# A change to a kernel

A Trainium2 kernel in raw Bass. Each change is traced through the code before it is run; then its result is given, and at the end why.

## The inputs

From the reference program:

~~~python
D_MODEL = 1024
BATCH = 1
SEQ = 256
DEPTH = 2
HEAD_DIM = 64
A_WIDTH = D_MODEL // 2
A_HEADS = A_WIDTH // HEAD_DIM
CHUNK = 128
B_WIDTH = D_MODEL // 2
CONV_WIDTH = 31
IN_WIDTH = 2 * A_WIDTH + 2 * B_WIDTH
ATTN_HEADS = D_MODEL // HEAD_DIM
DILATED_PATTERNS = ((128, 1), (512, 4), (2048, 16))
BLOCK = 128
ROPE_THETA = 10000.0
D_FF = 2816
FFN_CONV_WIDTH = 3
EPS = 1e-6
NEG = -1e30
DEPTH_2 = 1
N_BRANCH = 3
BRANCH_WIDTH = 512
SSM_HEADS = 8
SSM_HEAD_DIM = 64
SSM_INNER = 512
SSM_GROUPS = 2
SSM_STATE = 128
SSM_CONV = 4
SSD_CHUNK = 128
SSM_XBC = SSM_INNER + 2 * SSM_GROUPS * SSM_STATE
SB_HEADS = 4
SB_HEAD_DIM = 128
SB_INNER = 512
SB_BLOCK = 128
GDN_HEADS = 4
GDN_HEAD_DIM = 128
GDN_INNER = 512
GDN_CONV = 4
GDN_CHUNK = 64
MOE_GROUPS = 4
EXPERTS_PER_GROUP = 8
N_EXPERTS = 32
MOE_TOP_K = 2
EXPERT_FF = 512
MOE_BLOCK = 128
IN_SPLITS = (SSM_INNER, SSM_XBC, SSM_HEADS, 3 * SB_INNER, 3 * GDN_INNER, GDN_HEADS, GDN_HEADS, GDN_INNER, N_BRANCH * D_MODEL)
def setup_inputs(seed=0):
    out = dict(first_inputs(seed))
    for name, value in second_inputs(seed + 1).items():
        if name != "x":
            out[name + "_2"] = value
    return out
def setup_inputs(seed=0):
    import zlib
    import numpy as np
    out = dict(_drawn_inputs(seed))
    spreads = {}
    factors = {'even_b_in': 2.859,
     'even_v_ln_g': 6.631,
     'even_v_ln_b': 7.511,
     'even_b_s': 4.526,
     'even_conv_ln_g': 4.176,
     'even_conv_ln_b': 5.17,
     'odd_norm_g': 6.122,
     'ffn_norm_g': 2.906,
     'ffn_conv_b': 2.672,
     'norm_mix_2': 7.35,
     'norm_ffn_2': 6.083,
     'ssm_conv_b_2': 32.589,
     'ssm_d_2': 64.0,
     'ssm_norm_2': 29.573,
     'sb_q_norm_2': 8.0,
     'sb_k_norm_2': 8.0,
     'gdn_norm_2': 8.0,
     'b_group_2': 64.0,
     'b_router_2': 8.0}
    for name, (base, spread) in spreads.items():
        noise = np.random.default_rng([zlib.crc32(name.encode()), seed]).standard_normal(out[name].shape)
        drawn = base * np.exp(spread * noise) if base else spread * noise
        out[name] = jnp.asarray(drawn.astype(out[name].dtype))
    for name, factor in factors.items():
        out[name] = (out[name] * factor).astype(out[name].dtype)
    return out
~~~

## The kernel

This version passes the check below. Parts that the changes do not touch are left out, as marked.

~~~python
from contextlib import ExitStack
import numpy as np
import concourse.bass as bass
from concourse import mybir
F32 = mybir.dt.float32
F32R = mybir.dt.float32r
I32 = mybir.dt.int32
ALU = mybir.AluOpType
ACT = mybir.ActivationFunctionType
AX = mybir.AxisListType.X
ds = bass.ds
P = 128
T = 256
NT = T // P
D = 1024
KD = D // P
# ... lines 17 to 25 left out
RING = 4
ADA0 = 24
E = 32
EG = 4
# ... lines 30 to 35 stand in the diff
QKV1 = OUT0 + KD + 3 * KF
ADA1 = QKV1 + 3 * KD
OUT1 = ADA1 + 48 - ADA0
BLOCK2 = OUT1 + KD + 3 * KF
# ... lines 40 to 58 left out
def const_arrays():
# ... lines 60 to 78 left out
    out = {
        "eps": np.full((P, 1), EPS), "one": np.ones((P, 1)), "ones": np.ones((P, P)),
        "ident": j == t, "mean512": np.full((P, P), 1.0 / HALF),
# ... lines 82 to 87 left out
        "iota": np.tile(np.arange(P) % SLOTS, (P, 1)), "iota_e": np.tile(np.arange(E), (P, 1)),
# ... lines 89 to 103 left out
    def __call__(self, sem, k=1):
# ... lines 105 to 108 left out
class Arena:
    def __init__(self, tensor, size):
        self.t, self.at, self.size = tensor, 0, size
    def take(self, n):
        self.at += n
        assert self.at <= self.size, self.at
        return self.t[:, self.at - n:self.at]
def program(nc, A, out):
    cols, ncols = col_layout()
    consts = const_arrays()
    ctx = ExitStack()
    with ctx:
        def sb(name, shape, dt=F32):
            return ctx.enter_context(nc.sbuf_tensor(name, shape, dt))
        def sem(name):
            return ctx.enter_context(nc.semaphore(name))
        x = sb("x", [P, KD, T])
        h = sb("h", [P, KD, T])
        sq = sb("sq", [P, KD, T])
        rs = sb("rs", [P, 4, T])
        cat = sb("cat", [P, KD, T])
        ring = sb("ring", [P, RING, D])
        colp = sb("colp", [P, ncols])
        nconst = sum(v.shape[1] for v in consts.values())
        cst = sb("cst", [P, nconst])
        rows = sb("rows", [P, NROWS])
        mod = sb("mod", [P, 48])
# ... lines 136 to 141 stand in the diff
            K[name] = cst[:, at:at + v.shape[1]]
            at += v.shape[1]
        def col(name, i=0, n=1):
            a = cols[name][0] + i
# ... lines 146 to 149 left out
        with ExitStack() as first_block:
            def sb1(name, shape, dt=F32, stack=first_block):
                return stack.enter_context(nc.sbuf_tensor(name, shape, dt))
            w_hi, w_lo = sb1("w_hi", [P, RING, D], F32R), sb1("w_lo", [P, RING, D], F32R)
            r_hi, r_lo = sb1("r_hi", [P, KD, T], F32R), sb1("r_lo", [P, KD, T], F32R)
            with ExitStack() as mixers:
                MIXERS = 14016
                mixers_t = sb1("mixers", [P, MIXERS], stack=mixers)
# ... lines 158 to 164 stand in the diff
        consts_loaded = sem("consts_loaded")
        extra_loaded = sem("extra_loaded")
        panel_loaded = [sem(f"panel_loaded{b}") for b in range(RING)]
        panel_done = sem("panel_done")
# ... lines 169 to 180 left out
        dve_step = sem("dve_step")
# ... lines 182 to 206 left out
        mod_copied = sem("mod_copied")
        stored = sem("stored")
        events = {}
        def ev(name):
# ... lines 211 to 217 stand in the diff
            ap = (of or S2).take(n)
            names = "abcd"[:len(shape)]
            return ap if len(shape) == 1 else ap.rearrange(
                f"p ({' '.join(names)}) -> p {' '.join(names)}", **{k: s for k, s in zip(names[1:], shape[1:])})
        xb = buf(8, T)
        zs = buf(KH, T)
        gq = buf(12, T)
        gg = buf(KH, T)
        sq_kv = buf(12, T)
        ybr = buf(12, T)
        spin, spl, spe = buf(NT, 12), buf(NT, 12), buf(NT, 12)
        adt = buf(NT, 12)
        beta, beta_in, eg, beg, kdec = (buf(NT, 4) for _ in range(5))
        ea = buf(12)
        cums = buf(NT, 24)
        mdec, mdif, gdif = buf(NT, 8), buf(NT, 8), buf(NT, 4)
        qn = buf(1)
        g_kt, g_vt, g_er, g_kb, g_qd, g_dec, g_mt, g_at, g_d, g_dt, g_w, g_ml, g_r2 = (buf(4, T) for _ in range(13))
        g_s = buf(4, P)
        mark = S2.at
        m_xt, m_bt, m_xdd, m_g = buf(NT, HALF), buf(T), buf(HALF), buf(2, T)
        m_er, m_cd, m_h = buf(8, P), buf(8, P), buf(HALF)
        m_seg = cat
        S2.at = mark
        b_vt, b_l, b_lb, b_nk = buf(NT, HALF), buf(4, 3 * P), buf(4, 3 * P), buf(4, 3 * P)
        merged = cat
        BRANCHES = (0, 2, 1)
        gates8, gtmp = xb, zs[:, 0, :]
        gated = sem("gated")
# ... lines 247 to 269 stand in the diff
            def done(self, j=0, it=None, per=RING):
                self.eng.wait_ge(panel_done, self.n + j + 1 if it is None else it * per + (self.n + j + 1))
                return (self.n + j) % RING
# ... lines 273 to 286 left out
        def wait_split(eng, n, it=None):
# ... lines 288 to 291 left out
        a = Arena(mixers_t, MIXERS)
# ... lines 293 to 302 left out
        a = Arena(mixers_t, MIXERS)
# ... lines 304 to 307 left out
        vt1 = a.take(NT * D).rearrange("p (c f) -> p c f", c=NT)
# ... lines 309 to 314 left out
        r1 = a.take(2 * HEADS)
        block = ctx.enter_context(nc.Block())
        def statbank(n):
# ... lines 318 to 323 stand in the diff
        def _(sp):
            seen = Seen()
            n_panels = [0]
            panels_seen = Panels(sp)
            def load_panel(j=None, it=None, per=RING):
                n = n_panels[0] + (j or 0)
                slot = n % RING
# ... lines 331 to 336 left out
                if it is None:
                    src = A["panels"][n, :, :]
                else:
                    src = A["panels"][ds(it * per + n, 1), :, :].rearrange("o p k -> p (o k)")
                sp.dma_start(ring[:, slot, :], src).then_inc(panel_loaded[slot], 16)
# ... lines 342 to 346 left out
            def load_loop(count):
                with sp.Fori(0, count // RING) as it:
# ... lines 349 to 351 left out
            sp.dma_start(x[:, :, :], A["x"]).then_inc(consts_loaded, 16)
            early = 2 + P
            sp.dma_start(cst[:, 0:early], A["consts"][:, 0:early]).then_inc(consts_loaded, 16)
            sp.dma_start(colp[:, :], A["cols"]).then_inc(consts_loaded, 16)
            load_panels(4)
            sp.dma_start(cst[:, early:], A["consts"][:, early:]).then_inc(extra_loaded, 16)
            sp.dma_start(rows[:, :], A["rows"].partition_broadcast(P)).then_inc(extra_loaded, 16)
            sp.dma_start(ws0[:, :, :], A["even_w_s"]).then_inc(extra_loaded, 16)
            sp.dma_start(wsmall[:, :, :], A["w_small"]).then_inc(extra_loaded, 16)
# ... lines 361 to 382 left out
            def load_expert(e, s, before=None):
                if before is not None:
                    sp.wait_ge(M["C"], before)
                for part, dst in ((0, e_wg), (1, e_wu)):
                    sp.dma_start(dst[:, s, :, :].rearrange("p k f -> p (k f)"),
                                 A["experts"][e, part, :, :].rearrange("e p f -> p (e f)")).then_inc(M[f"gu_loaded{s}"], 16)
                if before is not None:
                    sp.wait_ge(M["E"], before)
                sp.dma_start(e_wd[:, s, :, :].rearrange("p k f -> p (k f)"),
                             A["experts"][e, 2, :, :].rearrange("e p f -> p (e f)")).then_inc(M[f"d_loaded{s}"], 16)
            for s in range(2):
                load_expert(slice(s, s + 1), s)
            with sp.Fori(1, E // 2) as it:
                for s in range(2):
                    load_expert(ds(it * 2 + s, 1), s, it * 2 + (s - 1))
            sp.wait_ge(M["flag"], 1)
            more = sp.value_load(flag_i[0:1, 0:1], min_val=0, max_val=1)
            with sp.If(more == 1):
                for p in range(1, PASSES):
                    with sp.Fori(0, E // 2) as it:
                        for s in range(2):
                            load_expert(ds(it * 2 + s, 1), s, it * 2 + (s - 1 + p * E))
            for half in range(2):
                sp.wait_ge(ev("x_out"), 4 * half + 4)
                sp.dma_start(out[:, 4 * half:4 * half + 4, :], x[:, 4 * half:4 * half + 4, :]).then_inc(stored, 16)
            sp.wait_ge(stored, 32)
        @block.tensor
        def _(pe):
# ... lines 411 to 417 left out
            def bank(b, it=None, per=1, later=0):
# ... lines 419 to 427 left out
            def split_matmul(o, w, r, start, stop):
                slot, c = w
                pe.matmul(o, w_hi[:, slot, c], r[0], start=start, stop=False, skip_group_check=True)
                pe.matmul(o, w_hi[:, slot, c], r[1], start=False, stop=False, skip_group_check=True)
                return pe.matmul(o, w_lo[:, slot, c], r[0], start=False, stop=stop, skip_group_check=True)
            def split_linear(b, first=False):
                for i in range(KD):
                    if first:
                        pe.wait_ge(h_ready, seen(h_ready))
                    mm = split_matmul(lin[b][:, 0:T], (b, slice(i * P, (i + 1) * P)), (r_hi[:, i, :], r_lo[:, i, :]),
# ... lines 438 to 446 left out
            def linear(rhs, count, k=KD, first=False):
                for m in range(count):
                    b = split_panel() if rhs is None else panel()
                    bank(b)
# ... lines 451 to 486 left out
            def ffn():
                for j in range(4):
                    b = split_panel(j)
                    bank(b)
                    split_linear(b, first=j == 0)
                with pe.Fori(1, KF // 2) as it:
# ... lines 493 to 649 left out
            def turned(dst, pairs, event):
                for i, s in enumerate(pairs):
                    mm = pe.transpose(dst[:, i * P:(i + 1) * P], s, K["ident"])
                mm.then_inc(event, 1)
# ... lines 654 to 672 left out
            for g in range(2):
                for c in range(NT):
                    mm = pe.matmul(statbank(1)[:, g * T + c * P:g * T + (c + 1) * P], xb[:, 4 + g, c * P:(c + 1) * P],
# ... lines 676 to 712 left out
            for c in range(NT):
                turned(mixbank(c), [gq[:, 4 + j, c * P:(c + 1) * P] for j in range(4)], ev("g_kt_turned"))
            for c in range(NT):
                pe.wait_ge(ev("g_kt_copied"), c + 1)
                turned(mixbank(c), [gq[:, 8 + j, c * P:(c + 1) * P] for j in range(4)], ev("g_vt_turned"))
            spread(stat, lambda i, c: beta[:, c, i:i + 1], K["ident"]).then_inc(ev("g_beta_ready"), 1)
# ... lines 719 to 737 left out
            for i in range(4):
                for c in range(NT):
                    mm = pe.transpose(stat[:, i, c * P:(c + 1) * P], g_mt[:, i, c * P:(c + 1) * P], K["ident"])
# ... lines 741 to 743 left out
            blocks = [(i, slice(c * P, (c + 1) * P)) for i in range(4) for c in range(NT)]
# ... lines 745 to 772 left out
            for ch in range(4):
                c, o = ch // 2, 64 * (ch % 2)
                s = slice(ch * 64, ch * 64 + 64)
# ... lines 776 to 802 left out
            for c in range(NT):
                turned(mixbank(c), [sq_kv[:, 8 + j, c * P:(c + 1) * P] for j in range(4)], ev("b_vt_turned"))
# ... lines 805 to 807 left out
            def bbank(i):
                return mixbank(i) if i < 2 else statbank(i)
# ... lines 810 to 836 left out
            for c in range(NT):
                for i in range(KD):
                    if c == 0:
                        pe.wait_ge(h_ready, seen(h_ready))
                    mm = pe.matmul(mixbank(0)[:, c * 36:(c + 1) * 36], h[:, i, c * P:(c + 1) * P], wsmall[:, i, 16:52],
                                   start=i == 0, stop=i == KD - 1, skip_group_check=True)
            mm.then_inc(ev("logits_ready"), 1)
            panels.settled()
# ... lines 845 to 853 stand in the diff
            pe.matmul(mixbank(0)[:, E:2 * E], K["ones"], assign[:, 0, :], start=False, stop=True, skip_group_check=True)
            pe.matmul(mixbank(0)[:, 2 * E:3 * E], K["ones"], assign[:, 0, :], start=True, stop=False, skip_group_check=True)
# ... lines 856 to 871 stand in the diff
                        m = half * 4 + j
                        mm = pe.matmul(lin[m // 2][:, (m % 2) * T:(m % 2 + 1) * T], e_yb[64 * half:64 * half + 64, j * P:(j + 1) * P],
# ... lines 874 to 934 stand in the diff
        @block.scalar
        def _(act):
            seen = Seen()
            panels = Panels(act)
            def norm(src, tiles, groups=1, width=D):
# ... lines 940 to 942 left out
            def split_hi(upto):
                for n in range(next_split[0], upto):
                    next_split[0] = n + 1
                    if is_split(n):
                        act.wait_ge(panel_loaded[n % RING], 16 * (n // RING + 1))
                        act.wait_ge(panel_done, n - RING + 1)
                        act.activation(w_hi[:, n % RING, :], ring[:, n % RING, :], ACT.Copy).then_inc(w_hi_ready, 1)
            def split_hi_loop(n, it):
                act.wait_ge(panel_loaded[n % RING], it * 16 + 16 * (n // RING + 1))
                act.wait_ge(panel_done, it * RING + (n - RING + 1))
                act.activation(w_hi[:, n % RING, :], ring[:, n % RING, :], ACT.Copy).then_inc(w_hi_ready, 1)
            def stream_norm(first=False, down=False):
# ... lines 955 to 967 left out
                norm_rest(1, D)
# ... lines 969 to 976 left out
            def take(dst, func=ACT.Copy, **kw):
                b = panels.done()
                act.activation(dst, lin[b][:, 0:T], func, **kw).then_inc(bank_free[b], 1)
# ... lines 980 to 982 left out
            def tap0(dst, b, w, bias):
                act.activation(dst, lin[b][:, 0:T], ACT.Identity, bias=bias, scale=w).then_inc(tap0_done, 1)
            def ffn(l):
# ... lines 986 to 988 left out
                with act.Fori(0, KF // 2) as it:
                    for j in range(4):
# ... lines 991 to 994 left out
                        tap0(ub[:, j, :], b, colp[:, ds(it * 2 + (w2 + tile), 1)], colp[:, ds(it * 2 + (cb + tile), 1)])
# ... lines 996 to 1002 left out
                with act.Fori(0, 4) as it:
# ... lines 1004 to 1017 left out
            with act.Fori(0, ADA0 // 4) as it:
                for j in range(4):
                    b = panels.done(j, it)
                    act.activation(modraw[:, ds(it * 4 + j, 1), :].rearrange("p n c -> p (n c)"), lin[b][:, 0:32], ACT.Copy)\
# ... lines 1022 to 1029 left out
            for j in range(KH):
                act.activation(cat[:, KH + j, :], cv0[:, j, :], ACT.Silu, bias=col("cln_b", j)).then_inc(yb_ready, 1)
# ... lines 1032 to 1040 left out
            for i in range(HEADS + 2):
                if i < HEADS:
# ... lines 1043 to 1045 left out
                    for c, (a0, a1) in enumerate(((0, P), (P, 3 * P))):
# ... lines 1047 to 1049 left out
                if i < HEADS and i % 2 == 1:
                    g = i // 2
                    act.wait_ge(panel_done, panels.n + 3)
                    act.activation(modraw[:, 3 * g:3 * g + 3, :], lin[2 + g % 2][:, 0:96], ACT.Copy)\
                        .then_inc(mod_copied, 1)
                    panels.n += 3
                if i >= 2:
# ... lines 1057 to 1060 left out
                    act.activation(pt1[:, g % 4, :], statbank(g)[:, 0:SC], ACT.Copy).then_inc(pt_copied, 1)
# ... lines 1062 to 1069 left out
            def conv_tiles(dst, count, w, bias, done):
                for n in range(count + 1):
                    if n < count:
                        tap0(dst[:, n, :], panels.done(n), w(n), bias(n))
                    if n:
                        panels.taken(n - 1)
                        ins = act.activation(dst[:, n - 1, :], dst[:, n - 1, :], ACT.Silu)
# ... lines 1077 to 1082 left out
            norm_rest(1, D)
            def shifted(half):
                for k in range(KD):
                    act.wait_ge(ev("h_scaled"), half * KD + k + 1)
                    act.activation(h[:, k, :], h[:, k, :], ACT.Identity, bias=mod[:, 3 * half * KD + k:3 * half * KD + k + 1])\
# ... lines 1088 to 1140 left out
            for n in range(1, 6):
                act.wait_ge(ev("g_w_ready"), n)
                act.activation(g_w, mixp[:, :, :], ACT.Copy).then_inc(ev("g_w_copied"), 1)
                gates(0, 3 + n, 4 + n)
            act.wait_ge(ev("g_wt_ready"), 1)
            act.activation(g_w, mixp[:, :, :], ACT.Copy).then_inc(ev("g_wt_copied"), 1)
# ... lines 1147 to 1166 left out
            act.activation(b_l, b_lb, ACT.Exp).then_inc(ev("b_exp_ready"), 1)
            gates(2, 6, 12)
            gates(1, 0, 12)
            stream_norm()
# ... lines 1171 to 1200 stand in the diff
                first += (POOL_SLOT - first) % RING
                with pool.Fori(0, (end - first + RING - 1) // RING) as it:
                    pool.wait_ge(w_hi_ready, it * RING + (splits_before(first) + 1))
                    pool.tensor_tensor(w_lo[:, POOL_SLOT, :], ring[:, POOL_SLOT, :], w_hi[:, POOL_SLOT, :].bitcast(F32),
                                       ALU.subtract).then_inc(w_split_pool, 1)
        @block.vector
        def _(dve):
            seen = Seen()
            panels = Panels(dve)
            def link(ins):
                ins.then_inc(dve_step, 1)
                dve.wait_ge(dve_step, seen(dve_step))
# ... lines 1213 to 1218 left out
            def split_lo_loop(n, it=None):
# ... lines 1220 to 1223 left out
                dve.tensor_tensor(w_lo[:, n % RING, :], ring[:, n % RING, :], w_hi[:, n % RING, :].bitcast(F32), ALU.subtract)\
                    .then_inc(w_split, 1)
            def split_stream(gain):
                dve.wait_ge(rs_ready, seen(rs_ready))
                at = {}
                for k in range(KD + 2):
# ... lines 1230 to 1237 left out
                    if k >= 2:
                        dve.wait_ge(dve_step, at["hi", k - 2])
                        dve.tensor_tensor(r_lo[:, k - 2, :], h[:, k - 2, :], r_hi[:, k - 2, :].bitcast(F32), ALU.subtract)\
                            .then_inc(h_ready, 1)
            def split_rows(tiles, src):
                link(dve.tensor_copy(r_hi[:, tiles, :], src))
                return dve.tensor_tensor(r_lo[:, tiles, :], src, r_hi[:, tiles, :].bitcast(F32), ALU.subtract)
# ... lines 1245 to 1259 left out
            def ffn(l):
# ... lines 1261 to 1266 left out
                def hidden(t, it, i):
                    return t[:, ds(it * 2 + i, 1), :].rearrange("p k t -> p (k t)")
# ... lines 1269 to 1271 left out
                def hidden_lo(it, i, step):
                    dve.wait_ge(dve_step, it * 8 + step)
                    dve.tensor_tensor(hidden(hid_lo, it, i), sgf[:, i, :], hidden(hid_hi, it, i).bitcast(F32), ALU.subtract)\
                        .then_inc(act_tile, 1)
                with dve.Fori(0, KF // 2) as it:
                    step = base
                    for j in range(4):
# ... lines 1279 to 1281 left out
                        dve.scalar_tensor_tensor(ub[:, j, 1:T], lin[b][:, 0:T - 1], colp[:, ds(it * 2 + (tile + 2 * KF), 1)],
# ... lines 1283 to 1290 left out
                        dve.scalar_tensor_tensor(ub[:, j, 2:T], lin[b][:, 0:T - 2], colp[:, ds(it * 2 + tile, 1)],
# ... lines 1292 to 1306 left out
                with dve.Fori(0, 4) as it:
# ... lines 1308 to 1316 left out
            def centre(src, n):
                dve.wait_ge(mean_ready, n + 1)
                dve.tensor_tensor(xc0, src, mixp[:, 2 * n:2 * n + 1, :].broadcast_to([P, KH, T]), ALU.subtract)\
                    .then_inc(centred, 1)
                dve.wait_ge(centred, n + 1)
            def modulations(first):
                link(dve.tensor_tensor(modraw, modraw, K["diag32"].unsqueeze(1).broadcast_to([P, 24, 32]), ALU.mult))
                link(dve.tensor_reduce(mod[:, first:first + 24], modraw, AX, ALU.add))
                link(dve.tensor_tensor(mod[:, first:first + 24], mod[:, first:first + 24], col("b_ada", first, 24), ALU.add))
            for half in range(2):
                dve.memset(hc0[:, 2 * half:2 * half + 2, 0:PADC], 0.0).then_inc(act_tile, 1)
# ... lines 1328 to 1342 left out
            with dve.Fori(1, CONV) as tap:
                for j in range(KH):
                    dve.wait_ge(conv_step, tap * KH + (j - 3))
                    dve.scalar_tensor_tensor(cv0[:, j, :], hc0[:, j, ds(tap, T)], colp[:, ds(tap * KH + (cols["conv_w"][0] + j), 1)],
                                             cv0[:, j, :], ALU.mult, ALU.add).then_inc(conv_step, 1)
            dve.wait_ge(extra_loaded, 64)
            link(dve.tensor_tensor(wsm0, ws0, K["upto"].unsqueeze(1).broadcast_to([P, 8, P]), ALU.mult))
# ... lines 1350 to 1364 left out
            for half in range(2):
                for c in range(NT):
                    o = 64 * half
                    ins = dve.tensor_tensor(xc0[o:o + 64, :, c * P:(c + 1) * P], mixp[o:o + 64, :, c * P:(c + 1) * P],
                                            bs[o:o + 64, :, half, :], ALU.add)
            link(ins)
            dve.tensor_tensor(cat[:, 0:KH, :], xc0, u0, ALU.mult).then_inc(ya_ready, 1)
            dve.wait_ge(ya_ready, 1)
            split_rows(slice(0, KH), cat[:, 0:KH, :]).then_inc(r_split, 1)
# ... lines 1374 to 1379 left out
            for j in range(KH):
                dve.wait_ge(yb_ready, j + 1)
                split_rows(slice(KH + j, KH + j + 1), cat[:, KH + j:KH + j + 1, :]).then_inc(r_split, 1)
# ... lines 1383 to 1479 left out
            dve.tensor_tensor(gdif, cums[:, :, 12:16], cums[:, :, 8:12], ALU.subtract).then_inc(ev("cums_copied"), 1)
# ... lines 1481 to 1505 left out
            for c in range(NT):
                dve.wait_ge(ev("m_xt_turned"), c + 1)
                dve.tensor_tensor(m_xt[:, c, :].rearrange("p (h d) -> p h d", d=HD), mixbank(c).rearrange("p (h d) -> p h d", d=HD),
                                  spl[:, c, 0:8].unsqueeze(2).broadcast_to([P, 8, HD]), ALU.mult).then_inc(ev("m_xt_copied"), 1)
            dve.wait_ge(ev("m_g_ready"), 1)
            link(dve.tensor_copy(m_bt, statbank(0)[:, 0:T]))
            dve.tensor_copy(m_g, statbank(1).rearrange("p (g t) -> p g t", g=2)).then_inc(ev("m_g_copied"), 1)
            dve.wait_ge(ev("m_xt_copied"), 1)
            dve.tensor_tensor(m_xdd.rearrange("p (h d) -> p h d", d=HD), m_xt[:, 0, :].rearrange("p (h d) -> p h d", d=HD),
                              mdec[:, 0, :].unsqueeze(2).broadcast_to([P, 8, HD]), ALU.mult).then_inc(ev("m_xdd_ready"), 1)
# ... lines 1516 to 1529 left out
            for k in range(2):
                ins = dve.tensor_tensor(m_cd[:, 4 * k:4 * k + 4, :], m_er[:, 4 * k:4 * k + 4, :],
                                        xb[:, 6 + k:7 + k, P:T].broadcast_to([P, 4, P]), ALU.mult)
# ... lines 1533 to 1537 left out
            for k in range(2):
                seg = m_seg[:, 4 * k:4 * k + 4, :]
                ins = dve.tensor_tensor(seg, seg, m_g[:, k:k + 1, :].broadcast_to([P, 4, T]), ALU.mult)
# ... lines 1541 to 1556 left out
            def per_head(ap):
                return ap.unsqueeze(2).broadcast_to([P, 4, P])
            def tokens(buf, c):
                return buf[:, 2 * c:2 * c + 2, :].rearrange("p a t -> p (a t)").rearrange("p (h d) -> p h d", h=4)
# ... lines 1561 to 1581 left out
            def masks(name):
                return K[name].unsqueeze(1).broadcast_to([P, 8, P])
# ... lines 1584 to 1592 left out
            link(dve.tensor_tensor(flat(g_dt), masks("ident"), flat(g_dt), ALU.subtract))
# ... lines 1594 to 1596 left out
            dve.tensor_tensor(flat(g_d), masks("ident"), flat(g_d), ALU.subtract).then_inc(ev("g_d_ready"), 1)
            dve.wait_ge(ev("g_d_ready"), 1)
            gate_branch(0, 0)
            for n in range(1, 6):
# ... lines 1601 to 1603 left out
                if n < 5:
                    link(dve.tensor_tensor(flat(g_ml), flat(g_mt), masks(f"lowT{n + 1}"), ALU.mult))
                    dve.wait_ge(ev("g_dd_ready"), n)
                    link(dve.tensor_tensor(g_dt, g_dt, stat[:, :, :], ALU.subtract))
                    dve.tensor_tensor(g_d, g_d, mixp[:, :, :], ALU.subtract).then_inc(ev("g_d_ready"), 1)
                    dve.wait_ge(ev("g_d_ready"), n + 1)
                else:
                    dve.tensor_tensor(g_dt, g_dt, stat[:, :, :], ALU.subtract).then_inc(ev("g_dt_final"), 1)
# ... lines 1612 to 1615 left out
            for ch in range(4):
                c, o = ch // 2, 64 * (ch % 2)
                vn, u = g_ml[o:o + 64, :, c * P:(c + 1) * P], g_kb[o:o + 64, :, c * P:(c + 1) * P]
                if ch:
                    dve.wait_ge(ev("g_ws_ready"), ch)
                    dve.tensor_tensor(vn, u, mixbank(0)[o:o + 64, :].rearrange("p (h d) -> p h d", h=4), ALU.subtract)\
# ... lines 1622 to 1656 left out
            for k in range(2):
                s = slice(2 * k, 2 * k + 2)
                dve.scalar_tensor_tensor(b_lb[:, s, :], zbanks(k), 0.0, b_l[:, s, :], ALU.min, ALU.subtract)
                ins = dve.scalar_tensor_tensor(b_nk[:, s, :], zbanks(k), 0.0, b_l[:, s, :], ALU.max, ALU.add)
            link(ins)
            before = K["before"].unsqueeze(1).broadcast_to([P, 4, P])
# ... lines 1663 to 1666 left out
            for k in range(2):
                s = slice(2 * k, 2 * k + 2)
                ins = dve.tensor_tensor(b_lb[:, s, :], b_lb[:, s, :], zbanks(k), ALU.subtract)
# ... lines 1670 to 1682 left out
            dve.memset(e_dT, 0.0).then_inc(M["dT"], 1)
            dve.memset(e_yb, 0.0).then_inc(M["yb"], 1)
            dve.memset(e_sg, 0.0).then_inc(M["hid"], 1)
            dve.memset(rankp, -1.0)
            dve.memset(wp, 0.0)
            dve.wait_ge(ev("logits_ready"), 1)
            a0 = ROWS["b_route"][0]
            link(dve.tensor_tensor(r_lg, mixbank(0)[:, 0:72].rearrange("p (c n) -> p c n", c=NT),
                                   rows[:, a0:a0 + 36].unsqueeze(1).broadcast_to([P, NT, 36]), ALU.add))
            def wide(ap, n):
                return ap.unsqueeze(2).broadcast_to([P, NT, n])
            def iota(n):
                return K["iota_e"][:, 0:n].unsqueeze(1).broadcast_to([P, NT, n])
            def first_max(onehot, values, best, n):
                link(dve.tensor_reduce(best, values, AX, ALU.max))
                link(dve.tensor_tensor(onehot, values, wide(best, n), ALU.is_equal))
                link(dve.scalar_tensor_tensor(onehot, onehot, -1000.0, iota(n), ALU.mult, ALU.add))
# ... lines 1700 to 1708 stand in the diff
                mask = r_goh[:, c, :].unsqueeze(2).broadcast_to([P, EG, E // EG])
                link(dve.tensor_tensor(dst, v, mask, ALU.mult))
            link(dve.tensor_scalar(r_goh, r_goh, -1.0, -NEG, ALU.add, ALU.mult))
            for c in range(NT):
                dst = r_ml[:, c, :].rearrange("p (g e) -> p g e", g=EG)
                mask = r_goh[:, c, :].unsqueeze(2).broadcast_to([P, EG, E // EG])
                link(dve.tensor_tensor(dst, dst, mask, ALU.add))
            first_max(r_oh1, r_ml, r_m1, E)
            link(dve.scalar_tensor_tensor(r_ml, r_oh1, NEG, r_ml, ALU.mult, ALU.add))
# ... lines 1718 to 1723 stand in the diff
            link(dve.scalar_tensor_tensor(r_rank, ranks, 1.0, assign, ALU.add, ALU.mult))
            link(dve.tensor_scalar(r_rank, r_rank, -1.0, None, ALU.add))
# ... lines 1726 to 1743 stand in the diff
            dve.wait_ge(ev("top_exp"), 1)
            link(dve.tensor_scalar(r_w1, r_e2, 1.0, None, ALU.add))
            link(dve.reciprocal(r_w1, r_w1))
            link(dve.tensor_tensor(r_w1, r_w1, r_pg, ALU.mult))
            link(dve.tensor_tensor(r_w2, r_w1, r_e2, ALU.mult))
            link(dve.tensor_tensor(r_oh1, r_oh1, wide(r_w1, E), ALU.mult))
            link(dve.tensor_tensor(r_oh2, r_oh2, wide(r_w2, E), ALU.mult))
            for p in range(PASSES):
                ins = dve.tensor_tensor(wp[:, :, p * E:(p + 1) * E], r_oh1, r_oh2, ALU.add)
            link(ins)
# ... lines 1754 to 1782 stand in the diff
                                         mod[:, 5 * KD + m:5 * KD + m + 1], x[:, m, :], ALU.mult, ALU.add)\
                    .then_inc(ev("x_out"), 1)
def kernel(**inputs):
# ... lines 1786 to 1801 left out
    def columns(w):
        n = w.shape[1] // P
        return w.reshape(KD, P, n, P).transpose(2, 1, 0, 3).reshape(n, P, D)
    def ffn(l):
        up = columns(g["ffn_w_up"][l]).reshape(2, KF, P, D).transpose(1, 0, 2, 3).reshape(2 * KF, P, D)
        return [up, g["ffn_w_down"][l].reshape(KF, P, D)]
# ... lines 1808 to 1810 left out
    stream = [_np.stack(order, axis=1).reshape(8, P, D), even[4:8], even[0:4], ada[0:ADA0], columns(g["even_w_out"][0])]
# ... lines 1812 to 1814 left out
    for i in (0, 2, 1):
        branch = g["w_branch_2"][0][i].reshape(KH, P, 4, T).transpose(2, 1, 0, 3).reshape(4, 1, P, D)
        pairs = gates[i * KD:(i + 1) * KD].reshape(4, 2, P, D)
        stream.append(_np.concatenate([branch, pairs], axis=1).reshape(12, P, D))
    stream.append(columns(g["w_out_2"][0]))
    panels = _np.ascontiguousarray(_np.concatenate(stream, axis=0))
    experts = _np.ascontiguousarray(_np.stack([
        g["w_gate_2"][0].reshape(E, KD, P, HALF).transpose(0, 2, 1, 3).reshape(E, P, KD * HALF),
        g["w_up_2"][0].reshape(E, KD, P, HALF).transpose(0, 2, 1, 3).reshape(E, P, KD * HALF),
        g["w_down_2"][0].reshape(E, KH, P, D).transpose(0, 2, 1, 3).reshape(E, P, KH * D)], axis=1))
# ... lines 1825 to 1844 left out
    return y.transpose(2, 1, 0).reshape(1, T, D)
~~~

## The check

Each version is built for the chip and then run in the instruction-level simulator with its race detector on. The run must end, and the outputs must be finite and agree with the reference within bounds. A version can fail by a data race, a semaphore race, a deadlock, NaN or inf, wrong values, a read of memory that it has not written, or a refusal by the build. The simulator fills memory that was never written with NaN and refuses most reads of bytes that still belong to an earlier tile. The race detector takes semaphore waits and drains, with what follows from them, as order. Queue order serves between TensorE's matmuls and transposes, except in the row-tile case below; on another engine it does not order a compute instruction's write after an earlier compute instruction's read, whatever the distance. It also counts as data races, when nothing orders them, two engines on one PSUM bank and 32-partition quadrant, reads included; two matmuls from different row tiles of one tiling mode into one bank and quadrant; and two Pool instructions in which different Q7 cores both read or both write the same 16 partitions, the cores being counted from each operand's start partition. A wait on an engine's compute instruction covers its earlier compute instructions. Most reads of SBUF or PSUM bytes last written under another tensor's name are refused, padding included.

## Change 1, to the kernel above

~~~diff
--- before.py
+++ after.py
@@ -30,6 +30,7 @@
 SLOTS = 64
 PASSES = T // SLOTS
 NE = E * PASSES
+QUAD = 4
 Z0, XBC0, DT0, SB0, GQ0, GAB0, GG0, BR0 = 0, 512, 1536, 1544, 3080, 4616, 4624, 5136
 LN_PANELS = 16
 OUT0 = LN_PANELS + ADA0
@@ -136,6 +137,8 @@
         gains = sb("gains", [P, 2 * KD])
         modraw = sb("modraw", [P, 24, 32])[:, :, :]
         c_act = sb("c_act", [P, KD])
+        wsmall = sb("wsmall", [P, KD, 52])
+        flag_i = sb("flag_i", [P, 1], I32)[:, :]
         ARENA = 33008
         K, at = {}, 0
         for name, v in consts.items():
@@ -158,7 +161,13 @@
             hid_hi, hid_lo = sb1("hid_hi", [P, KF, T], F32R), sb1("hid_lo", [P, KF, T], F32R)
             ub = sb1("ub", [P, 4, T])
             sgf = sb1("sgf", [P, 2, T])
-        arena_t = sb("arena", [P, ARENA])
+        with ExitStack() as second_block:
+            arena_t = sb1("arena", [P, ARENA], stack=second_block)
+        MOE = 27648
+        assert MOE + 2 * NT * D + 2 * NT * QUAD * SLOTS <= ARENA
+        moe_t = sb("moe_arena", [P, MOE])
+        h_tm_hi, h_tm_lo = sb("h_tm_hi", [P, NT, D], F32R), sb("h_tm_lo", [P, NT, D], F32R)
+        e_sel = sb("e_sel", [P, 2, NT, QUAD * SLOTS], F32R)
         lin = [ctx.enter_context(nc.psum_tensor(f"lin{b}", [P, 512], F32)) for b in range(4)]
         stat = ctx.enter_context(nc.psum_tensor("stat", [P, 4, T], F32))
         mixp = ctx.enter_context(nc.psum_tensor("mixp", [P, 4, T], F32))
@@ -211,7 +220,6 @@
             if name not in events:
                 events[name] = sem(name)
             return events[name]
-        wsmall = sb("wsmall", [P, KD, 52])
         S2 = Arena(arena_t, ARENA)
         def buf(*shape, of=None):
             n = int(np.prod(shape))
@@ -247,23 +255,21 @@
         def zbanks(k):
             ps = (mixp, stat)[k][:, :, :].rearrange("p (b a) t -> p b (a t)", b=2)
             return ps[:, :, 0:3 * P]
-        a = Arena(arena_t, ARENA)
+        a = Arena(moe_t, MOE)
         e_wg, e_wu = buf(2, KD, HALF, of=a), buf(2, KD, HALF, of=a)
         e_wd = buf(2, KH, D, of=a)
-        h_tm = buf(NT, D, of=a)
-        e_sel, e_selw = buf(2, NT, SLOTS, of=a), buf(2, NT, P, of=a)
-        e_hg, e_hgT_flat, e_sg, e_hid, e_yb = buf(512, of=a), buf(512, of=a), buf(T, of=a), buf(T, of=a), buf(512, of=a)
-        e_hgT = e_hgT_flat.rearrange("p (j h s) -> p j h s", j=4, h=2)
+        e_selw = buf(2, NT, P, of=a)
+        e_sg, e_hid, e_yb = buf(T, of=a), buf(T, of=a), buf(512, of=a)
+        e_hgT = (cat, h)
         e_dT = buf(512, of=a)
         e_hidT = e_dT[:, 0:T].rearrange("p (j h s) -> p j h s", j=2, h=2)
-        rankp, wp = buf(NT, NE + 2, of=a), buf(NT, NE + 2, of=a)
+        rankp, wp = buf(NT, NE + 2 * QUAD, of=a), buf(NT, NE + 2 * QUAD, of=a)
         r_lg, r_ml, r_oh1, r_oh2, assign, r_rank = (buf(NT, n, of=a) for n in (36, E, E, E, E, E))
         r_goh, r_ge = buf(NT, EG, of=a), buf(NT, EG, of=a)
         r_best, r_at, r_m1, r_m2, r_e2, r_pg, r_w1, r_w2 = (buf(NT, of=a) for _ in range(8))
         r_cnt = buf(1, of=a)
-        flag_i = ctx.enter_context(nc.sbuf_tensor("flag_i", [P, 1], I32))[:, :]
-        M = {n: sem(f"moe_{n}") for n in ("gu_loaded0", "gu_loaded1", "d_loaded0", "d_loaded1", "sel", "selw", "hg", "hgT",
-                                          "silu", "hid", "dT", "yb", "A", "B", "C", "D", "E", "F", "y", "flag")}
+        M = {n: sem(f"moe_{n}") for n in ("gu_loaded0", "gu_loaded1", "d_loaded0", "d_loaded1", "sel", "selw", "hgT",
+                                          "silu", "hid", "dT", "yb", "A", "C", "D", "E", "F", "y", "flag")}
         class Panels:
             def __init__(self, eng):
                 self.eng, self.n, self.free = eng, 0, [0] * 4
@@ -318,6 +324,8 @@
             return stat[:, 2 * (n % 2):2 * (n % 2) + 2, :].rearrange("p a t -> p (a t)")
         def mixbank(n):
             return mixp[:, 2 * (n % 2):2 * (n % 2) + 2, :].rearrange("p a t -> p (a t)")
+        def turn_bank(g):
+            return statbank(g - 1) if g in (1, 2) else mixbank(1)
         def downbank(n):
             return statbank(n) if n < 2 else mixbank(n)
         @block.sync
@@ -845,9 +853,9 @@
             pe.wait_ge(M["dT"], 1)
             for g in range(4):
                 pe.matmul(lin[g][:, :], e_dT[:, 0:P], cst[:, 0:512], start=True, stop=False, skip_group_check=True)
-                if g:
-                    pe.wait_ge(ev("ht_copied"), g)
-                turned(mixbank(1), [h[:, (g % 2) * 4 + j, (g // 2) * P:(g // 2 + 1) * P] for j in range(4)], ev("ht_turned"))
+                if g == 3:
+                    pe.wait_ge(ev("ht_copied"), 1)
+                turned(turn_bank(g), [h[:, (g % 2) * 4 + j, (g // 2) * P:(g // 2 + 1) * P] for j in range(4)], ev("ht_turned"))
             pe.wait_ge(ev("assigned"), 1)
             pe.matmul(mixbank(0)[:, 0:E], K["before"], assign[:, 0, :], start=True, stop=True, skip_group_check=True)
             pe.matmul(mixbank(0)[:, E:2 * E], K["before"], assign[:, 1, :], start=True, stop=False, skip_group_check=True)
@@ -856,16 +864,14 @@
             pe.matmul(mixbank(0)[:, 2 * E:3 * E], K["ones"], assign[:, 1, :], start=False, stop=True, skip_group_check=True)\
                 .then_inc(ev("ranks_ready"), 1)
             pe.wait_ge(ev("ht_copied"), 4)
-            def moe_gather(s):
-                for c in range(NT):
-                    for half in range(2):
-                        mm = pe.matmul(statbank(0)[64 * half:64 * half + 64, :], e_sel[:, s, c, :],
-                                       h_tm[:, c, half * 512:(half + 1) * 512], start=c == 0, stop=c == 1, skip_group_check=True)
+            def moe_gather(quad, part, bank):
+                for j in range(2):
+                    k = slice((2 * part + j) * P, (2 * part + j + 1) * P)
+                    for c in range(NT):
+                        for n, t in enumerate((h_tm_hi, h_tm_lo)):
+                            mm = pe.matmul(bank[:, j * T:(j + 1) * T], t[:, c, k], e_sel[:, quad % 2, c, :],
+                                           start=c == 0 and n == 0, stop=c == 1 and n == 1, skip_group_check=True)
                 mm.then_inc(M["A"], 1)
-            def moe_turn():
-                for j in range(4):
-                    mm = pe.transpose(statbank(1)[:, j * P:(j + 1) * P], e_hg[:, j * P:(j + 1) * P], K["ident"])
-                mm.then_inc(M["B"], 1)
             def moe_combine():
                 for j in range(4):
                     for half in range(2):
@@ -874,61 +880,59 @@
                                        e_dT[64 * half:64 * half + 64, T:2 * T], start=False, stop=False, skip_group_check=True)
                 return mm
             pe.wait_ge(M["sel"], 1)
-            moe_gather(0)
-            pe.wait_ge(M["hg"], 1)
-            moe_turn()
-            pe.wait_ge(M["sel"], 2)
-            moe_gather(1)
+            for part in range(4):
+                if part >= 2:
+                    pe.wait_ge(M["hgT"], part - 1)
+                moe_gather(0, part, statbank(part))
             def moe_step(it, s):
-                pe.wait_ge(M[f"gu_loaded{s}"], it * 32 + 32)
-                pe.wait_ge(M["hgT"], it * 2 + (s + 1))
-                pe.wait_ge(M["hid"], it * 2 + (s + 1))
+                quad, slot = s // QUAD, s % 2
+                pe.wait_ge(M[f"gu_loaded{slot}"], it * 128 + (s // 2 + 1) * 32)
+                pe.wait_ge(M["hgT"], it * 8 + (4 * quad + 4))
+                pe.wait_ge(M["hid"], it * 8 + (s + 1))
                 for k in range(KD):
-                    lhs = e_hgT[:, k % 4, k // 4, :]
+                    lhs = e_hgT[quad][:, k, s % QUAD * SLOTS:(s % QUAD + 1) * SLOTS]
                     for half in range(2):
                         o = mixbank(0)[64 * half:64 * half + 64, :]
-                        pe.matmul(o[:, 0:T], lhs, e_wg[:, s, k, half * T:(half + 1) * T], start=k == 0, stop=k == KD - 1,
+                        pe.matmul(o[:, 0:T], lhs, e_wg[:, slot, k, half * T:(half + 1) * T], start=k == 0, stop=k == KD - 1,
                                   skip_group_check=True)
                     for half in range(2):
                         o = mixbank(0)[64 * half:64 * half + 64, :]
-                        mm = pe.matmul(o[:, T:2 * T], lhs, e_wu[:, s, k, half * T:(half + 1) * T], start=False,
+                        mm = pe.matmul(o[:, T:2 * T], lhs, e_wu[:, slot, k, half * T:(half + 1) * T], start=False,
                                        stop=k == KD - 1, skip_group_check=True)
                 mm.then_inc(M["C"], 1)
-                pe.wait_ge(M["yb"], it * 2 + (s + 1))
-                pe.wait_ge(M["dT"], it * 2 + (s + 1))
+                pe.wait_ge(M["yb"], it * 8 + (s + 1))
+                pe.wait_ge(M["dT"], it * 8 + (s + 1))
                 moe_combine().then_inc(M["F"], 1)
-                pe.wait_ge(M["hg"], it * 2 + (s + 2))
-                moe_turn()
-                pe.wait_ge(M["hid"], it * 2 + (s + 2))
-                pe.wait_ge(M["selw"], it * 2 + (s + 1))
+                pe.wait_ge(M["hid"], it * 8 + (s + 2))
+                pe.wait_ge(M["selw"], it * 8 + (s + 1))
                 for j in range(2):
                     pe.transpose(mixbank(1)[:, j * P:(j + 1) * P], e_hid[:, j * P:(j + 1) * P], K["ident"])
                 for c in range(NT):
-                    mm = pe.transpose(mixbank(1)[:, T + c * P:T + (c + 1) * P], e_selw[:, s, c, :], K["ident"])
+                    mm = pe.transpose(mixbank(1)[:, T + c * P:T + (c + 1) * P], e_selw[:, slot, c, :], K["ident"])
                 mm.then_inc(M["D"], 1)
-                pe.wait_ge(M["sel"], it * 2 + (s + 3))
-                moe_gather(s)
-                pe.wait_ge(M[f"d_loaded{s}"], it * 16 + 16)
-                pe.wait_ge(M["dT"], it * 2 + (s + 2))
-                pe.wait_ge(M["hgT"], it * 2 + (s + 2))
+                pe.wait_ge(M["sel"], it * 2 + (quad + 2))
+                pe.wait_ge(M["hgT"], it * 8 + (s + 4))
+                moe_gather(quad + 1, s % QUAD, statbank(0))
+                pe.wait_ge(M[f"d_loaded{slot}"], it * 64 + (s // 2 + 1) * 16)
+                pe.wait_ge(M["dT"], it * 8 + (s + 2))
                 for k in range(4):
                     for half in range(2):
                         mm = pe.matmul(statbank(1)[64 * half:64 * half + 64, :], e_hidT[:, k % 2, k // 2, :],
-                                       e_wd[:, s, k, half * 512:(half + 1) * 512], start=k == 0, stop=k == 3, skip_group_check=True)
+                                       e_wd[:, slot, k, half * 512:(half + 1) * 512], start=k == 0, stop=k == 3, skip_group_check=True)
                 mm.then_inc(M["E"], 1)
             def moe_last(e):
                 pe.wait_ge(M["yb"], e + 2)
                 pe.wait_ge(M["dT"], e + 2)
                 moe_combine().then_inc(M["y"], 1)
-            with pe.Fori(0, E // 2) as it:
-                moe_step(it, 0)
-                moe_step(it, 1)
+            with pe.Fori(0, E // 8) as it:
+                for s in range(8):
+                    moe_step(it, s)
             pe.wait_ge(M["flag"], 1)
             more = pe.value_load(flag_i[0:1, 0:1], min_val=0, max_val=1)
             with pe.If(more == 1):
-                with pe.Fori(E // 2, NE // 2) as it:
-                    moe_step(it, 0)
-                    moe_step(it, 1)
+                with pe.Fori(E // 8, NE // 8) as it:
+                    for s in range(8):
+                        moe_step(it, s)
                 moe_last(NE - 1)
             with pe.Else():
                 moe_last(E - 1)
@@ -1171,30 +1175,34 @@
             shifted(1)
             for g in range(4):
                 act.wait_ge(ev("ht_turned"), g + 1)
-                act.activation(h_tm[:, g // 2, (g % 2) * 512:(g % 2 + 1) * 512], mixbank(1), ACT.Copy).then_inc(ev("ht_copied"), 1)
+                act.activation(h_tm_hi[:, g // 2, (g % 2) * 512:(g % 2 + 1) * 512], turn_bank(g), ACT.Copy).then_inc(ev("ht_hi"), 1)
             act.wait_ge(ev("route_in"), 1)
             act.activation(r_ge, r_ge, ACT.Exp).then_inc(ev("group_exp"), 1)
             act.wait_ge(ev("top_in"), 1)
             act.activation(r_e2, r_e2, ACT.Exp).then_inc(ev("top_exp"), 1)
-            act.wait_ge(M["B"], 1)
-            act.activation(e_hgT_flat, statbank(1), ACT.Copy).then_inc(M["hgT"], 1)
+            def turned_tokens(quad, part, bank):
+                act.activation(e_hgT[quad % 2][:, 2 * part:2 * part + 2, :].rearrange("p k t -> p (k t)"), bank, ACT.Copy)\
+                    .then_inc(M["hgT"], 1)
+            for part in range(4):
+                act.wait_ge(M["A"], part + 1)
+                turned_tokens(0, part, statbank(part))
             def moe_step(it, s):
-                act.wait_ge(M["C"], it * 2 + (s + 1))
-                act.wait_ge(M["hid"], it * 2 + (s + 1))
+                act.wait_ge(M["C"], it * 8 + (s + 1))
+                act.wait_ge(M["hid"], it * 8 + (s + 1))
                 act.activation(e_sg, mixbank(0)[:, 0:T], ACT.Silu).then_inc(M["silu"], 1)
-                act.wait_ge(M["B"], it * 2 + (s + 2))
-                act.activation(e_hgT_flat, statbank(1), ACT.Copy).then_inc(M["hgT"], 1)
-                act.wait_ge(M["E"], it * 2 + (s + 1))
+                act.wait_ge(M["A"], it * 8 + (s + 5))
+                turned_tokens(s // QUAD + 1, s % QUAD, statbank(0))
+                act.wait_ge(M["E"], it * 8 + (s + 1))
                 act.activation(e_yb, statbank(1), ACT.Copy).then_inc(M["yb"], 1)
-            with act.Fori(0, E // 2) as it:
-                moe_step(it, 0)
-                moe_step(it, 1)
+            with act.Fori(0, E // 8) as it:
+                for s in range(8):
+                    moe_step(it, s)
             act.wait_ge(M["flag"], 1)
             more = act.value_load(flag_i[0:1, 0:1], min_val=0, max_val=1)
             with act.If(more == 1):
-                with act.Fori(E // 2, NE // 2) as it:
-                    moe_step(it, 0)
-                    moe_step(it, 1)
+                with act.Fori(E // 8, NE // 8) as it:
+                    for s in range(8):
+                        moe_step(it, s)
         @block.gpsimd
         def _(pool):
             for first, end in ((OUT0, ADA1), (OUT1, BLOCK2)):
@@ -1700,9 +1708,16 @@
                 link(dve.tensor_reduce(r_at, onehot, AX, ALU.min))
                 link(dve.tensor_scalar(r_at, r_at, 1000.0, None, ALU.add))
                 link(dve.tensor_tensor(onehot, iota(n), wide(r_at, n), ALU.is_equal))
+            def lower_tokens(g):
+                dve.wait_ge(ev("ht_hi"), g + 1)
+                c, d = g // 2, slice((g % 2) * 512, (g % 2 + 1) * 512)
+                dve.tensor_tensor(h_tm_lo[:, c, d], turn_bank(g), h_tm_hi[:, c, d].bitcast(F32), ALU.subtract)\
+                    .then_inc(ev("ht_copied"), 1)
             groups, experts = r_lg[:, :, 0:EG], r_lg[:, :, EG:EG + E]
             first_max(r_goh, groups, r_best, EG)
             dve.tensor_tensor(r_ge, groups, wide(r_best, EG), ALU.subtract).then_inc(ev("route_in"), 1)
+            for g in range(3):
+                lower_tokens(g)
             for c in range(NT):
                 v = experts[:, c, :].rearrange("p (g e) -> p g e", g=EG)
                 dst = r_ml[:, c, :].rearrange("p (g e) -> p g e", g=EG)
@@ -1718,6 +1733,7 @@
             first_max(r_oh2, r_ml, r_m2, E)
             dve.tensor_tensor(r_e2, r_m2, r_m1, ALU.subtract).then_inc(ev("top_in"), 1)
             dve.tensor_tensor(assign, r_oh1, r_oh2, ALU.add).then_inc(ev("assigned"), 1)
+            lower_tokens(3)
             dve.wait_ge(ev("assigned"), 1)
             dve.wait_ge(ev("ranks_ready"), 1)
             ranks = mixbank(0)[:, 0:2 * E].rearrange("p (c n) -> p c n", c=NT)
@@ -1726,18 +1742,17 @@
             for p in range(PASSES):
                 ins = dve.tensor_scalar(rankp[:, :, p * E:(p + 1) * E], r_rank, -float(p * SLOTS), None, ALU.add)
             link(ins)
-            def select(dst, e):
+            def select(quad, e):
                 for c in range(NT):
-                    ins = dve.tensor_scalar(dst[:, c, :], K["iota"][:, 0:SLOTS], rankp[:, c, e], None, ALU.is_equal)
+                    ins = dve.tensor_tensor(e_sel[:, quad % 2, c, :].rearrange("p (e s) -> p e s", e=QUAD),
+                                            K["iota"][:, 0:SLOTS].unsqueeze(1).broadcast_to([P, QUAD, SLOTS]),
+                                            rankp[:, c, e].unsqueeze(2).broadcast_to([P, QUAD, SLOTS]), ALU.is_equal)
                 ins.then_inc(M["sel"], 1)
             def weigh(dst, e):
                 for c in range(NT):
                     ins = dve.tensor_scalar(dst[:, c, :], K["iota"], rankp[:, c, e], wp[:, c, e], ALU.is_equal, ALU.mult)
                 ins.then_inc(M["selw"], 1)
-            def gathered():
-                dve.tensor_copy(e_hg, statbank(0)).then_inc(M["hg"], 1)
-            select(e_sel[:, 0, :, :], slice(0, 1))
-            select(e_sel[:, 1, :, :], slice(1, 2))
+            select(0, slice(0, QUAD))
             dve.wait_ge(ev("group_exp"), 1)
             link(dve.tensor_reduce(r_pg, r_ge, AX, ALU.add))
             link(dve.reciprocal(r_pg, r_pg))
@@ -1754,29 +1769,24 @@
             link(dve.tensor_reduce(r_cnt, mixbank(0)[:, 2 * E:3 * E], AX, ALU.max))
             dve.tensor_scalar(flag_i, r_cnt, float(SLOTS), None, ALU.is_gt).then_inc(M["flag"], 1)
             weigh(e_selw[:, 0, :, :], slice(0, 1))
-            dve.wait_ge(M["A"], 1)
-            gathered()
-            dve.wait_ge(M["A"], 2)
-            dve.wait_ge(M["B"], 1)
-            gathered()
+            select(1, slice(QUAD, 2 * QUAD))
             def moe_step(it, s):
-                dve.wait_ge(M["A"], it * 2 + (s + 1))
-                select(e_sel[:, s, :, :], ds(it * 2 + (s + 2), 1))
-                dve.wait_ge(M["silu"], it * 2 + (s + 1))
+                if s % QUAD == 0:
+                    dve.wait_ge(M["A"], it * 8 + (s + 4))
+                    select(s // QUAD, ds(it * 8 + (s + 2 * QUAD), QUAD))
+                dve.wait_ge(M["silu"], it * 8 + (s + 1))
                 dve.tensor_tensor(e_hid, e_sg, mixbank(0)[:, T:2 * T], ALU.mult).then_inc(M["hid"], 1)
-                dve.wait_ge(M["D"], it * 2 + (s + 1))
+                dve.wait_ge(M["D"], it * 8 + (s + 1))
                 dve.tensor_copy(e_dT, mixbank(1)).then_inc(M["dT"], 1)
-                weigh(e_selw[:, 1 - s, :, :], ds(it * 2 + (s + 1), 1))
-                dve.wait_ge(M["A"], it * 2 + (s + 3))
-                gathered()
-            with dve.Fori(0, E // 2) as it:
-                moe_step(it, 0)
-                moe_step(it, 1)
+                weigh(e_selw[:, 1 - s % 2, :, :], ds(it * 8 + (s + 1), 1))
+            with dve.Fori(0, E // 8) as it:
+                for s in range(8):
+                    moe_step(it, s)
             more = dve.value_load(flag_i[0:1, 0:1], min_val=0, max_val=1)
             with dve.If(more == 1):
-                with dve.Fori(E // 2, NE // 2) as it:
-                    moe_step(it, 0)
-                    moe_step(it, 1)
+                with dve.Fori(E // 8, NE // 8) as it:
+                    for s in range(8):
+                        moe_step(it, s)
             dve.wait_ge(M["y"], 1)
             for m in range(KD):
                 dve.scalar_tensor_tensor(x[:, m, :], lin[m // 2][:, (m % 2) * T:(m % 2 + 1) * T],
~~~

### Trace

1. The diff in order.
- QUAD = 4.
- `wsmall` and `flag_i` are allocated before `first_block`.
- `arena` closes; `moe_arena` (27648 floats), `h_tm_hi`, `h_tm_lo` and `e_sel` (F32R) follow.
- MoE buffers: `e_hg` is gone, `e_hgT = (cat, h)`, and `rankp`/`wp` are padded to NE + 8. Semaphores `hg` and `B` go.
- `turn_bank`: g = 0, 3 use mixbank(1), g = 1 uses statbank(0), g = 2 uses statbank(1).
- PE: `moe_gather` yields transposed tokens per quad of experts; `moe_turn` goes; the loops take eight experts a trip.
- ACT: `h_tm_hi`, `turned_tokens`, same loop shape.
- DVE: `lower_tokens`, quad `select`; `gathered()` goes.

2. Space. `moe_t` takes 24576 (weights) + 512 (`e_selw`) + 1024 (`e_sg`, `e_hid`, `e_yb`) + 512 (`e_dT`) + 2·272 (`rankp`, `wp`) + 72 + 320 + 16 + 16 + 1 = 27593 floats, within 27648. Then 27648 + 4096 + 1024 = 32768, within 33008, so the assert holds and the peak stays at the arena's end. `first_block` needs 12288 + 14016 = 26304 floats, below the arena, so the earlier `wsmall` costs nothing there.

3. Do the new names get written before they are read? `h_tm_hi` and `h_tm_lo` are filled by four g writes of 512 columns over two c. `e_sel` is written whole per quad and c. `cat` and `h` keep their own names. `e_dT`, `e_yb`, `e_sg`, `rankp` and `wp` are memset. Floats 27648 and up overlay `b_vt`, `b_l`, `b_lb`, `b_nk`, whose PE users precede `ht_turned`. Closed, as far as the printed lines reach.

4. Turning tokens. PE does g = 0, 1, 2 into three different banks. Before g = 3 it waits `ht_copied` >= 1, after ACT and DVE have both read mixbank(1) for g = 0. DVE runs `lower_tokens(0..2)` after `route_in`, waiting `ht_hi` 1, 2, 3; ACT produces these without needing anything later from DVE. ACT's g = 3 needs PE's g = 3, which needs only `lower_tokens(0)`. `lower_tokens(3)` follows `assigned`. There is no cycle. DVE reads each bank only after ACT's read of it finished, so the bank × quadrant collision rule on the Trainium skill's PSUM page is kept.

5. Gather values. The output is [feature, slot]: stationary `t[:, c, k]` is tokens × 128 features and moving `e_sel` is tokens × 256 slots. The hi and lo parts over two c make four matmuls into one half bank. The second half's `start` clears bits, not data, and the first half is already complete. `e_hgT[quad][:, k, 64·(s%4)…]` picks the expert. Values close.

6. Prologue counts. Parts 0, 1 go to stat 0, 1; part 2 waits hgT 1, part 3 waits hgT 2. A = 4 and hgT = 4 at the end. Step n = it·8 + s makes A = n + 5, and ACT waits n + 5, then makes hgT = n + 5. PE before its gather waits hgT >= n + 4, that is the previous copy out of statbank(0). For n = 0, 13, 127 the thresholds are 4, 17, 131. Quad Q needs hgT >= 4Q + 4: n = 4 asks 8, made by steps 0–3. No deadlock.

7. `e_sel` reuse. DVE at n = 4Q waits A >= 4Q + 4, when the gathers of quad Q are complete, and writes quad Q + 2 into that slot. PE asks sel >= Q + 2, and the prologue gives 2. The last select starts at 120 + 4 + 8 = 132 and ends at 136 = NE + 8. In bounds.

8. `e_hgT` reuse. ACT at step n writes the other buffer after C >= n + 1, so PE has finished every earlier expert. `h` is first overwritten at step 0, after the transposes. Weights: expert n sits in slot n % 2 and needs (n//2 + 1)·32 = it·128 + (s//2 + 1)·32; `d_loaded` matches with 16. `yb`, `dT`, `hid`, `selw` ask n + 1 or n + 2, which their memsets and the steps supply.

9. The removed waits. Which of them also guarded mixbank(0)? DVE reads it late in its prologue: `link(dve.tensor_reduce(r_cnt, mixbank(0)[:, 2 * E:3 * E], AX, ALU.max))`, after `select(0, ...)`, the `group_exp` and `top_exp` work and the `wp` writes. PE's first step writes the same bank: `pe.matmul(o[:, 0:T], lhs, e_wg[...], start=k == 0, ...)` with `o = mixbank(0)[64*half...]`. Columns 64–95 lie inside 0:T, so the bytes overlap too.
Before the change, DVE did `gathered()` (M["hg"]) after this reduce; PE waited `hg` >= 1 before `moe_turn`, and hgT came from B. The reduce was therefore ordered before step 0.

10. What orders it now? PE's step 0 waits are:
- `gu_loaded0` >= 32: the first expert load is issued with `before=None`, so it carries no DVE progress from this late point in the printed code.
- `hgT` >= 4: ACT increments after A = 1..4. PE's gathers wait for `ht_copied` >= 4, made by `lower_tokens(3)` before `select(0)`, for `sel` >= 1 and for hgT. `sel` = 1 is `select(0)`, before the reduce on DVE.
- `hid` >= 1: met by `dve.memset(e_sg, 0.0).then_inc(M["hid"], 1)`, long before routing.
ACT's own chain ends at `top_in`, also before the reduce. Its wait on `flag` stands after the loop, as does PE's. `sel` = 2, `flag` and `selw` = 1 are increments after the reduce, but PE meets `selw` and `sel` >= 2 only later in step 0, after its mixbank(0) matmuls.

11. Could a wait on an earlier DVE instruction cover the reduce? No: a wait covers instructions up to the one that incremented, and the reduce is younger than `select(0)`. The ranks reads precede `select(0)` and stay ordered; only the count's read is exposed. PE write and DVE read meet in one bank and all quadrants with nothing between them, a race that could also corrupt `flag_i`.

12. Forecast. The layout, loop counts and slot reuse close. The one fault found is lost order between the `r_cnt` reduce and the first gate matmul on mixbank(0), missing on every schedule. The race detector should report it at the first MoE step, before any wrong value shows.

Verdict before the run: it fails with a data race (chance of passing: 6 in 100).

### Result

The version failed with a data race.

~~~text
PsumBankConflict: PSUM bank conflict (core 0): PE WRITE(mixp) and the earlier DVE READ(mixp) both use PSUM bank 6, partitions 0-31, and nothing orders them: the earlier instruction is DVE instruction #1180 and engine PE is only synchronized with DVE instructions through #1167.
Prior Instruction I-10376 : DVE TensorReduce wait:S[dve_step]>=417 out=[dt.float32@moe_arena_set+27592:[[27648, 128], [1, 1]]] in=[dt.float32@mixp_set+64:[[1024, 128], [1, 32]]] op=AluOpType.max axis=AxisListType.X  update:S[dve_step]++1
Current Instruction I-6001 :  PE Matmult wait:S[moe_hid]>=R[PE_tmp_5998] out=[dt.float32@mixp_set:[[1024, 64], [1, 256]]] in=[dt.float32@moe_arena_set:[[27648, 128], [1, 256]], dt.float32@cat_set:[[2048, 128], [1, 64]]] start_tensor_calc=True stop_tensor_calc=False tile_size=(128, 64) tile_position=(0, 0) 
~~~

## Trying a fix

Steps 9 to 11 found it: DVE instruction #1180 is the r_cnt TensorReduce reading mixp, bank 6, which I-6001, the first e_wg matmul, writes after its moe_hid wait. PE knows DVE only through #1167. Waiting for M["flag"], incremented after that reduce, supplies the missing order.

~~~diff
--- before.py
+++ after.py
@@ -925,4 +925,5 @@
                 pe.wait_ge(M["dT"], e + 2)
                 moe_combine().then_inc(M["y"], 1)
+            pe.wait_ge(M["flag"], 1)
             with pe.Fori(0, E // 8) as it:
                 for s in range(8):
~~~

The flag write follows the linked reduce on DVE, so PE's first gate matmul comes after the mixbank(0) read. DVE reaches that write with ranks_ready, group_exp and top_exp only, none of which needs MoE step 0, so no cycle arises. The later flag wait stays satisfied. Counts through A, hgT, hid, sel and both e_hgT buffers recount cleanly; a hidden fault in the loops is the remaining risk. Chance of passing: 86 in 100.

The patched version passed the check.

The run confirms that the added wait orders the reported pair and that the loops pass the check; the patched version was not run on a chip. It cures the fault and gives up the overlap of PE's first gate matmuls with the DVE prologue up to the `flag` write. The forecast's "with ranks_ready, group_exp and top_exp only" is false: DVE also waits for `logits_ready` and `ht_hi`, neither needing step 0. The count pair could stand right after `select(0, ...)`, with the wait kept.

## Why change 1 failed

The Trainium skill's PSUM page gives the deciding rule: accesses of two engines to one bank and quadrant need an order, reads included. Before the change `gathered()` stood after the count read, and its `hg` increment reached PE before step 0. On a chip an overlap raises `PSUM_COLLISION` and can corrupt the read, and the matmul overwrites columns 64–95, so `flag_i` can be wrong. Whether the two meet depends on timing (not run).

The trace in hindsight. The forecast before the first run was right. Steps 9 to 11 decided it, and they hold: they name the removed `hg` path, the two accesses and the increments that PE really waits for. Recounted: `moe_t` uses 27593 floats, the gather needs `hgT` >= n + 4, and the last select covers columns 132 to 135. Step 8 is wrong on one source: `selw` has no memset, and its first count comes from the prologue's `weigh`; the threshold is still met. Step 3 rests partly on left-out lines for the older users of the overlaid bytes. The patched version keeps the layout, the `turn_bank` order, the quad gather and the slot counts of steps 2 to 8, so those doubts are settled for the simulator on the paths that the check ran. No second fault showed.

To carry over. When a change removes a copy and its semaphore from a prologue, list every earlier access on that engine that the increment covered, above all a late PSUM read, and check that some remaining wait orders each one before the other engine's next access to that bank and quadrant.
